# A change to a kernel

A Trainium2 kernel in raw Bass. Each change is traced through the code before it is run; then its result is given, and at the end why.

## The inputs

From the reference program:

~~~python
D_MODEL = 2048
BATCH = 1
SEQ = 256
DEPTH = 1
HEAD_DIM = 128
DIL_GROUPS = ((128, 1), (512, 4), (2048, 16))
HEADS_PER_DIL_GROUP = 4
N_HEADS_A = HEADS_PER_DIL_GROUP * len(DIL_GROUPS)
N_HEADS_B = 4
WIDTH_A = N_HEADS_A * HEAD_DIM
WIDTH_B = N_HEADS_B * HEAD_DIM
A_OUT = HEADS_PER_DIL_GROUP * HEAD_DIM
D_IN = 3 * WIDTH_A + 3 * WIDTH_B + 2 * D_MODEL
D_FF = 5632
CONV_WIDTH = 3
PLE_DIM = 256
BLOCK = 128
RMS_EPS = 1e-6
ALIBI_MAX = 8.0
N_Q_HEADS = 16
N_KV_HEADS = 2
HEAD_DIM_2 = 64
Q_PER_KV = N_Q_HEADS // N_KV_HEADS
WINDOW = 128
ATTN_WIDTH = N_Q_HEADS * HEAD_DIM_2
KV_WIDTH = N_KV_HEADS * HEAD_DIM_2
SSM_GROUP = 16
SSM_GROUPS = 32
SSM_WIDTH = SSM_GROUP * SSM_GROUPS
SSM_STATE = 64
DT_MIN = 0.001
DT_MAX = 0.1
IN_COLS = ATTN_WIDTH + 2 * KV_WIDTH + SSM_WIDTH + 2 * D_MODEL
NEG_BIG = -1e30
_drawn_inputs = setup_inputs
def setup_inputs(seed=0):
    out = dict(first_inputs(seed))
    for name, value in second_inputs(seed + 1).items():
        if name != "x":
            out[name + "_2"] = value
    return out
def setup_inputs(seed=0):
    import zlib
    import numpy as np
    out = dict(_drawn_inputs(seed))
    spreads = {}
    factors = {'conv_b': 6.741,
     'attn_norm_g_2': 8.0,
     'b_in_2': 8.0,
     'attn_sinks_2': 8.0,
     'ssm_a_re_2': 64.0,
     'ssm_a_im_2': 64.0,
     'ssm_log_dt_2': 64.0,
     'ssm_b_re_2': 64.0,
     'ssm_b_im_2': 64.0,
     'ssm_c_re_2': 64.0,
     'ssm_c_im_2': 64.0,
     'b_glu_2': 8.0,
     'ffn_norm_g_2': 5.733,
     'conv_b_2': 8.0,
     'final_norm_g_2': 7.775}
    for name, (base, spread) in spreads.items():
        noise = np.random.default_rng([zlib.crc32(name.encode()), seed]).standard_normal(out[name].shape)
        drawn = base * np.exp(spread * noise) if base else spread * noise
        out[name] = __import__('jax').numpy.asarray(drawn.astype(out[name].dtype))
    for name, factor in factors.items():
        out[name] = (out[name] * factor).astype(out[name].dtype)
    return out
~~~

## The kernel

This version passes the check below. Parts that the changes do not touch are left out, as marked.

~~~python
import math
from contextlib import ExitStack
import numpy as np
import concourse.bass as bass
from concourse import mybir
F32 = mybir.dt.float32
F32R = mybir.dt.float32r
I32 = mybir.dt.int32
ALU = mybir.AluOpType
ACT = mybir.ActivationFunctionType
AX = mybir.AxisListType
P = 128
TOK = 256
D = 2048
DT = D // P
FF = 5632
FT = FF // P
EPS = 1e-6
NEG = -1e30
PIECE_KT = 4
GROUP = 256
RING = 4
CROSSED = ((0, 0), (1, 0), (0, 1), (1, 1), (0, 2), (0, 3), (1, 2), (1, 3))
ACROSS = tuple((s, j) for j in range(4) for s in range(2))
DILATIONS = (1, 4, 16)
QA, KA, VA, QB, KB, VB, GATE_A, GATE_B = 0, 12, 24, 36, 40, 44, 48, 64
HEADS_A, HEADS_B = 12, 4
HEADS_2, KV_2, HD_2 = 16, 2, 64
Q2, K2, V2, U2, GATE_AT, GATE_SSM, PROJ2 = 0, 8, 9, 10, 14, 30, 46
STATE_TILES, STATE_BLOCK, STATE_RING = 16, 4, 4
ORDER_2 = [U2, U2 + 2, K2] + list(range(Q2, K2, 2)) + list(range(GATE_AT, PROJ2, 2))
LEAD = 4
# ... lines 33 to 36 left out
def which(place, count, n):
    return [u for u in range(count) if place(u) == n]
BLK = 384
TAB = {"dist0": (0, BLK), "dist1": (BLK, BLK), "dist2": (2 * BLK, BLK), "penb": (3 * BLK, BLK),
       "distw": (4 * BLK, BLK),
       "tri": (5 * BLK, P), "ident": (5 * BLK + P, P), "ones": (5 * BLK + 2 * P, P)}
TAB_COLS = 5 * BLK + 3 * P
SIN, COS, NEG_SIN = 0, 1, 2
STATE_IM, STATE_RE = 0, 1
# ... lines 46 to 53 left out
PAR_COLS = _at
class Stage:
    def __init__(self, name, slots, bodies, x, x_ready, evac):
        self.name, self.slots, self.bodies = name, slots, bodies
        self.x, self.x_ready, self.evac = x, x_ready, evac
        self.crossed, self.spare, self.late, self.hi_first = (), None, {}, None
        self.written_out = 1
        self.pieces = [-(-kt // PIECE_KT) for _, _, kt, _ in slots]
        self.ppb = sum(self.pieces)
        assert self.ppb % RING == 0
    def walk(self, first):
        crossed = self.crossed if first else ()
        return list(crossed) + [(s, j) for s, n in enumerate(self.pieces) for j in range(n) if (s, j) not in crossed]
    def through(self, i, s):
        if isinstance(i, int) and i == 0:
            return max(n for n, (at, _) in enumerate(self.walk(True)) if at == s) + 1
        return i * self.ppb + sum(self.pieces[:s + 1])
def place(stages):
    piece = group = 0
    done = {"act": 0, "dve": 0}
    owner, before, last = [], [], {}
# ... lines 75 to 86 left out
        st.owner, st.before = owner, before
    return piece, group
def build(nc, a, out):
    with ExitStack() as ctx:
        def sb(name, shape, dt=F32, scope=ctx):
            return scope.enter_context(nc.sbuf_tensor(name, shape, dt))
        def sem(name):
            return ctx.enter_context(nc.semaphore(name))
        hT = sb("hT", [P, DT, TOK])
        with ExitStack() as scope:
            m2T = sb("m2T", [P, DT, TOK], scope=scope)
        act_hi = sb("act_hi", [P, DT, TOK], F32R)
        act_lo = sb("act_lo", [P, DT, TOK], F32R)
        w_raw = sb("w_raw", [P, RING, PIECE_KT, GROUP])
# ... lines 101 to 114 left out
        eps, one = small_c[:, 0:1], small_c[:, 1:2]
        def table(name):
            at, n = TAB[name]
            return tab[:, at:at + n]
        def param(name, j):
            return par[:, PAR[name][0] + j:PAR[name][0] + j + 1]
        def param_at(name, j):
            return par[:, bass.ds(PAR[name][0] + j, 1)]
        ident, ones, tri = table("ident"), table("ones"), table("tri")
        def over(kept, *buffers):
            with ExitStack() as scope:
                if kept:
                    sb(f"skip{len(names)}", [P, kept], scope=scope)
                names.append(kept)
                return [sb(*b, scope=scope) for b in buffers]
        names = []
        T = TOK
# ... lines 132 to 157 left out
        bank = [ctx.enter_context(nc.psum_tensor(f"bank{i}", [P, 512], F32)) for i in range(2)]
        ps_a = [ctx.enter_context(nc.psum_tensor(f"ps_a{i}", [P, 512], F32)) for i in range(2)]
        ps_t = [ctx.enter_context(nc.psum_tensor(f"ps_t{i}", [P, 512], F32)) for i in range(2)]
        ps_o = ctx.enter_context(nc.psum_tensor("ps_o", [P, 512], F32))
        ps_n = ctx.enter_context(nc.psum_tensor("ps_n", [P, 512], F32))
# ... lines 163 to 168 left out
        piece_used = sem("piece_used")
# ... lines 170 to 197 left out
        def cols(w, kt, x0, step, at=0):
            return (a[w], lambda i: i * (step // G * P) + at // G * P, kt, x0)
        def main_x(first):
            return lambda j: (split_ready, first + j + 1)
        act_x, f_x, p_x = (act_hi, act_lo), (f_hi, f_lo), (p_hi, p_lo)
        G = GROUP
        SPLIT = {}
# ... lines 205 to 249 left out
        def bodies(eng, st, body):
            for i in range(st.written_out):
                body(i, i == 0)
            if st.bodies > st.written_out:
                with eng.Fori(st.written_out, st.bodies) as i:
                    body(i, False)
        def bank_of(st, i, s):
            if st.spare and isinstance(i, int) and i == 0 and s < 2:
                return st.spare[s]
            return bank[(st.group0 + s) % 2]
# ... lines 260 to 281 left out
                def states(n):
                    for m in which(lambda m: at_state(m) - 2 if m >= STATE_RING else 6 + m // 2, STATE_TILES, n):
                        if m >= STATE_RING:
                            sp.wait_ge(x_used, m - STATE_RING + 1)
                        else:
                            sp.wait_ge(ple_used, 8)
                        sp.dma_start(bc_pad[:, m % STATE_RING, :, :], a["bc_pad"][:, m, :, :]
                                     ).then_inc(bc_landed[m % STATE_RING], 16)
# ... lines 290 to 321 left out
        def _(pe):
            def mm(o, l, r, start, stop):
                return pe.matmul(o, l, r, start=start, stop=stop, skip_group_check=True)
            def stream(st, beside=None):
                xh, xl = st.x
                def body(i, first):
                    for at, (s, j) in enumerate(st.walk(first)):
                        _, _, kt, x0 = st.slots[s]
                        ps = bank_of(st, i, s)
                        if j == 0 and isinstance(i, int):
                            before = st.before[st.group0 + i * len(st.slots) + s]
                            if before is not None:
                                eng, n = st.owner[before]
                                pe.wait_ge(evacuated[eng], n)
                        elif j == 0:
                            pe.wait_ge(evacuated[st.evac], st.evac0 + i * len(st.slots) + s - 1)
                        q = st.piece0 + i * st.ppb + at
                        k = at % RING
                        n = min(PIECE_KT, kt - j * PIECE_KT)
                        if first and s == 0 and st.hi_first is not None:
                            pe.wait_ge(hi_ready, q + 1)
                            for t in range(n):
                                if t % 2 == 0:
                                    pe.wait_ge(x_hi_ready, st.hi_first + 2 * j + t // 2 + 1)
                                for c in range(2):
                                    mm(ps[:, c * TOK:(c + 1) * TOK], w_hi[:, k, t, c * P:(c + 1) * P],
                                       xh[:, x0 + j * PIECE_KT + t, :], j == 0 and t == 0 and c == 0, False)
                            pe.wait_ge(lo_ready, q + 1)
                            for t in range(n):
                                for c in range(2):
                                    mm(ps[:, c * TOK:(c + 1) * TOK], w_lo[:, k, t, c * P:(c + 1) * P],
                                       xh[:, x0 + j * PIECE_KT + t, :], False, False)
                            pe.wait_ge(*st.x_ready(j))
                            for t in range(n):
                                for c in range(2):
                                    last = mm(ps[:, c * TOK:(c + 1) * TOK], w_hi[:, k, t, c * P:(c + 1) * P],
                                              xl[:, x0 + j * PIECE_KT + t, :], False, j == st.pieces[s] - 1 and t == n - 1)
                            last.then_inc(piece_used, 1)
                            if beside:
                                beside(at)
                            continue
                        if first and s == 0 and st.x_ready:
                            pe.wait_ge(*st.x_ready(j))
                        pe.wait_ge(hi_ready, q + 1)
                        for t in range(n):
                            x = x0 + j * PIECE_KT + t
                            for c in range(2):
                                o = ps[:, c * TOK:(c + 1) * TOK]
                                w = w_hi[:, k, t, c * P:(c + 1) * P]
                                mm(o, w, xh[:, x, :], j == 0 and t == 0 and c == 0, False)
                                mm(o, w, xl[:, x, :], False, False)
                        pe.wait_ge(lo_ready, q + 1)
                        for t in range(n):
                            x = x0 + j * PIECE_KT + t
                            for c in range(2):
                                last = mm(ps[:, c * TOK:(c + 1) * TOK], w_lo[:, k, t, c * P:(c + 1) * P],
                                          xh[:, x, :], False, j == st.pieces[s] - 1 and t == n - 1)
                        last.then_inc(piece_used, 1)
                        if isinstance(i, int) and beside:
                            beside(i * st.ppb + at)
                bodies(pe, st, body)
            def sum_squares(n):
                if n == 0:
                    pe.wait_ge(tab_landed, 16)
                if n == 2:
                    pe.wait_ge(quarters_added, 1)
                    mm(ps_n[:, 0:TOK], ones, eT[:, 0, :], True, False)
                    mm(ps_n[:, 0:TOK], ones, eT[:, 1, :], False, True).then_inc(sum_ready, 1)
                    return
                pe.wait_ge(sq_used, 8 * pooled(n) + 7)
                mm(ps_n[:, 0:TOK], ones, sq_sum(n)[:, 0, :], True, False)
                mm(ps_n[:, 0:TOK], ones, sq_sum(n)[:, 1, :], False, False)
                pe.wait_ge(sq_ready, 8 * pooled(n) + 8)
                mm(ps_n[:, 0:TOK], ones, sq_slot(n, 1)[:, 0, :], False, False)
                mm(ps_n[:, 0:TOK], ones, sq_slot(n, 1)[:, 1, :], False, True).then_inc(sum_ready, 1)
            def sums_beside(n):
                return lambda piece: sum_squares(n) if piece == {0: 7, 2: 9, 5: 3}[n] else None
            def turn_values(n):
                tile = (VA + 2 * n) if n < HEADS_A // 2 else VB + 2 * n - HEADS_A
                if n >= 2:
                    pe.wait_ge(v_kept, n - 1)
                for t in range(4):
                    last = pe.transpose(ps_t[n % 2][:, t * P:(t + 1) * P],
                                        proj1[:, tile + t // 2, (t % 2) * P:(t % 2) * P + P], ident)
                last.then_inc(v_turned, 1)
            def mixer_1(n):
                if n == 4:
                    pe.wait_ge(evacuated["dve"], st_mix.evac0)
                if n in (4, 5, 6):
                    turn_values(2 * n - 8)
                    turn_values(2 * n - 7)
                for u in which(at_unit, 8, n):
                    h, qt = u // 2, u % 2
                    if u:
                        pe.wait_ge(sc_read, u)
                    keys = P * (qt + 1)
                    for g in range(3):
                        o = ps_a[g // 2][:, (g % 2) * keys:(g % 2) * keys + keys]
                        last = mm(o, proj1[:, QA + 4 * g + h, qt * P:qt * P + P],
                                  proj1[:, KA + 4 * g + h, 0:keys], g != 1, g != 0)
                    last.then_inc(sc_ready, 1)
                for u in which(lambda u: at_unit(u) + 4, 8, n):
                    pe.wait_ge(p_norm, u + 1)
                    if u == 0:
                        pe.wait_ge(v_kept, 6)
                    for b in range(3 * (u % 2 + 1)):
                        last = pe.transpose(ps_t[b // 4][:, (b % 4) * P:(b % 4) * P + P],
                                            s_buf[:, u % 2, b * P:(b + 1) * P], ident)
                    last.then_inc(p_turned, 1)
                for u in which(lambda u: at_unit(u) + 6, 8, n):
                    h, qt = u // 2, u % 2
                    pe.wait_ge(pt_kept, u + 1)
                    if u:
                        pe.wait_ge(o_kept, u)
                    for b in range(3 * (qt + 1)):
                        g, kt = b // (qt + 1), b % (qt + 1)
                        last = mm(ps_o[:, 0:P], proj1[:, VA + 4 * g + h, kt * P:kt * P + P],
                                  pT_buf[:, b * P:(b + 1) * P], b == 0, b == 3 * (qt + 1) - 1)
                    last.then_inc(o_ready, 1)
                if n == at_stick(0) - 1:
                    pe.wait_ge(pt_kept, 8)
                    turn_values(6)
                    turn_values(7)
                for h in which(lambda h: at_stick(h) + 6, HEADS_B, n):
                    pe.wait_ge(w_ready, h + 1)
                    if h == 0:
                        pe.wait_ge(o_kept, 8)
                    else:
                        pe.wait_ge(ob_kept, h)
                    v = proj1[:, VB + h, :]
                    mm(ps_o[:, 0:TOK], v[:, 0:P], t_b[:, 0:TOK], True, False)
                    mm(ps_o[:, P:TOK], v[:, P:TOK], t_b[:, TOK:BLK], False, True).then_inc(ob_ready, 1)
                for h in which(at_stick, HEADS_B, n):
                    if h == 0:
                        pe.wait_ge(sc_read, 8)
                    q, k = proj1[:, QB + h, :], proj1[:, KB + h, :]
                    mm(ps_a[0][:, 0:TOK], k[:, 0:P], q, True, True)
                    mm(ps_a[0][:, TOK:BLK], k[:, P:TOK], q[:, P:TOK], False, True).then_inc(zb_ready, 1)
                for h in which(lambda h: at_stick(h) + 4, HEADS_B, n):
                    pe.wait_ge(sp_ready, h + 1)
                    if h == 0:
                        pe.wait_ge(v_kept, 8)
                    mm(ps_t[0][:, 0:TOK], tri, sp_b[:, 0:TOK], True, False)
                    mm(ps_t[0][:, P:TOK], ones, sp_b[:, TOK:BLK], False, True)
                    mm(ps_t[0][:, TOK:BLK], tri, sp_b[:, TOK:BLK], False, True).then_inc(cum_ready, 1)
            def mixer_2(n):
                if n == 3:
                    sum_squares(4)
                for m in which(at_state, STATE_TILES, n):
                    if m % 8 == 0:
                        pe.wait_ge(biased_ready, m // 8 + 1)
                    pe.wait_ge(bc_landed[m % STATE_RING], 16 * (m // STATE_RING + 1))
                    if m >= 2:
                        pe.wait_ge(v_read, m - 1)
                    u = proj2[:, U2 + m // STATE_BLOCK, :]
                    mm(ps_a[m % 2][:, 0:TOK], bc_pad[:, m % STATE_RING, 0, :], u, True, True)
                    mm(ps_a[m % 2][:, TOK:], bc_pad[:, m % STATE_RING, 1, :], u, False, True).then_inc(v_ready, 1)
                for m in which(lambda m: at_state(m) + 6, STATE_TILES, n):
                    k = m % STATE_BLOCK
                    if k == 0 and m:
                        pe.wait_ge(y_kept, m // STATE_BLOCK)
                    pe.wait_ge(x_ready, m + 1)
                    pe.wait_ge(x_im_ready, m + 1)
                    mm(ps_o[:, 0:TOK], cz[:, m % 2, 0, :], xs[:, m % 2, 0, :], k == 0, False)
                    mm(ps_o[:, 0:TOK], cz[:, m % 2, 1, :], xs[:, m % 2, 1, :], False, k == 3).then_inc(x_used, 1)
                if n == at_head(0) - 4:
                    pe.wait_ge(biased_ready, 3)
                    for t in range(2):
                        last = pe.transpose(ps_t[0][:, t * P:(t + 1) * P], proj2[:, V2, t * P:(t + 1) * P], ident)
                    last.then_inc(v_turned, 1)
                for h in which(at_head, HEADS_2, n):
                    if h == 0:
                        pe.wait_ge(pad_ready, 1)
                    else:
                        pe.wait_ge(sc_read, 8 + h)
                    pe.wait_ge(biased_ready, 4 + h // 4)
                    j, half = h // (HEADS_2 // KV_2), h % 2
                    q, k = proj2[:, Q2 + h // 2, :], kpad[:, j, half, :]
                    mm(ps_t[0][:, 0:P], q[:, 0:P], k[:, 0:P], True, True)
                    mm(ps_t[0][:, P:BLK], q[:, P:TOK], k, False, True).then_inc(sc_ready, 1)
                for h in which(lambda h: at_head(h) + 5, HEADS_2, n):
                    pe.wait_ge(p_norm, 8 + h + 1)
                    for b in range(3):
                        last = pe.transpose(ps_t[1][:, b * P:(b + 1) * P], s2_buf[:, h % 2, b * P:(b + 1) * P], ident)
                    last.then_inc(p_turned, 1)
                for h in which(lambda h: at_head(h) + 7, HEADS_2, n):
                    j, half = h // (HEADS_2 // KV_2), h % 2
                    if h == 0:
                        pe.wait_ge(pad_ready, 2)
                    pe.wait_ge(pt_kept, 8 + h + 1)
                    if half == 0 and h:
                        pe.wait_ge(o_kept, 8 + h // 2)
                    mm(ps_n[:, 0:P], vpad[:, j, half, 0, :], pT2_buf[:, 0:P], half == 0, half == 1)
                    mm(ps_n[:, P:TOK], vpad[:, j, half, 0, :], pT2_buf[:, P:2 * P], False, False)
                    last = mm(ps_n[:, P:TOK], vpad[:, j, half, 1, :], pT2_buf[:, 2 * P:BLK], False, half == 1)
                    if half:
                        last.then_inc(o_ready, 1)
            pe.wait_ge(zeros, 1)
            for _ in range(12):
                mm(ps_n[:, 0:TOK], rstd[:, 0:P], rstd[:, :], True, True)
            stream(st_in, sums_beside(0))
            stream(st_mix, mixer_1)
            stream(st_rest)
            stream(st_branch)
            stream(st_out)
            sum_squares(1)
            stream(st_up, sums_beside(2))
            stream(st_down)
            stream(st_ple, lambda piece: sum_squares(3) if piece == 0 else None)
            stream(st_gate)
            stream(st_in2, mixer_2)
            stream(st_in2b)
            stream(st_glu)
            stream(st_in2c)
            stream(st_branch2)
            stream(st_out2)
            stream(st_up2, sums_beside(5))
            stream(st_down2)
            sum_squares(6)
        @block.scalar
        def _(act):
            def hi(st):
                def piece(i, j, s):
                    q = st.piece0 + i * st.ppb + j
                    k = j % RING
                    n = min(PIECE_KT, st.slots[s][2])
                    act.wait_ge(raw_landed[k], 16 * (st.piece0 // RING + j // RING + 1) + i * (16 * st.ppb // RING))
                    if not (isinstance(i, int) and q < RING):
                        act.wait_ge(piece_used, q - RING + 1)
                    act.activation(w_hi[:, k, 0:n, :], w_raw[:, k, 0:n, :], ACT.Copy).then_inc(hi_ready, 1)
                return piece
            def ahead(st, pieces):
                for at in pieces:
                    hi(st)(0, at, st.walk(True)[at][0])
            def stream(st, epilogue=None, beside=None, carried=None, carry_at=None, ahead=0, late=None):
                return with_epilogue(act, st, hi(st), epilogue, beside, carried, carry_at, ahead, late)
            def whole(st, i, s):
                act.wait_ge(piece_used, st.piece0 + st.through(i, s))
            def square(n, j, k, src):
                if not (n == 0 and isinstance(j, int) and j < 2):
                    act.wait_ge(sq_used, 8 * pooled(n) + j - 1)
                act.activation(sq_slot(n, k), src, ACT.Square).then_inc(sq_ready, 1)
            def copy_to(st, dst, norm=None):
                def ep(i, s):
                    whole(st, i, s)
                    pair = i * len(st.slots) + s
                    ps = bank_of(st, i, s)[:, :].rearrange("p (c t) -> p c t", c=2)
                    if norm is not None:
                        square(norm, pair, s % 2, ps)
                    act.activation(dst[:, bass.ds(2 * pair, 2), :], ps, ACT.Copy).then_inc(evacuated["act"], 1)
                return ep
            def square_residual(st, n, done, done0):
                def ep(i, s):
                    pair = i * len(st.slots) + s
                    act.wait_ge(done, done0 + pair + 1)
                    square(n, pair, s % 2, hT[:, bass.ds(2 * pair, 2), :])
                return ep
            def root(n):
                act.wait_ge(sum_ready, n + 1)
                act.activation(rstd[:, :], ps_n[:, 0:TOK], ACT.Sqrt, bias=eps[:, 0:1],
                               scale=1.0 / D).then_inc(std_ready, 1)
            def round_up(n, c):
                ready, st, gain = {0: ((x_landed[c], 16), st_in, "g_mix_pre"),
                                   2: ((resid_ready, 2 * c + 1), st_up, "g_ffn_pre"),
                                   3: ((resid_ready, 8 + 2 * c + 2), st_gate, None),
                                   4: ((ple_used, 2 * c + 2), st_in2, "attn_norm_g_2"),
                                   5: ((evacuated["dve"], st_out2.evac0 + 2 * c + 2), st_up2, "ffn_norm_g_2")}[n]
                act.wait_ge(*ready)
                if n == 0 and c == 0:
                    act.wait_ge(first_landed, 16)
                if n in (4, 5):
                    act.wait_ge(piece_used, st.piece0 - 3 + c)
                elif n:
                    act.wait_ge(piece_used, (st_down if n == 3 else st).piece0)
                if gain is None:
                    act.activation(act_hi[:, 4 * c:4 * c + 4, :], hT[:, 4 * c:4 * c + 4, :], ACT.Copy).then_inc(x_hi_ready, 2)
                    return
                for t in range(4 * c, 4 * c + 4):
                    if n == 2 and t == 4 * c + 2:
                        act.wait_ge(resid_ready, 2 * c + 2)
                    last = act.activation(act_hi[:, t, :], hT[:, t, :], ACT.Copy, scale=param(gain, t))
                    if t % 2:
                        last.then_inc(x_hi_ready, 1)
            def norm_beside(n):
                def beside(piece):
                    if piece < 4:
                        round_up(n, piece)
                    if n == 2 and piece < 4 or n == 0 and 4 <= piece < 8:
                        for j in (2 * (piece % 4), 2 * (piece % 4) + 1):
                            square(n, j, j % 2, hT[:, 2 * j:2 * j + 2, :])
                    if piece == (7 if n else 11):
                        root(n)
                return beside
            def open_gates(st):
                def ep(i, s):
                    n = (st.group0 - st_mix.group0) + i * len(st.slots) + s
                    if st is st_mix and s < 6:
                        return
                    act.wait_ge(evacuated["dve"], st_mix.evac0 + n + 1)
                    x = proj1[:, bass.ds(QB + 2 * n, 2), :]
                    act.activation(x, x, ACT.Tanh, scale=0.5).then_inc(gates_open, 1)
                return ep
            def add_bias(st):
                def ep(i, s):
                    tile = ORDER_2[{st_in2: 0, st_in2b: 20, st_in2c: 21}[st] + s]
                    gate = tile >= GATE_AT
                    act.wait_ge(evacuated["dve"], st.evac0 + s + 1)
                    for c in range(2):
                        x = proj2[:, tile + c, :]
                        if gate:
                            last = act.activation(x, x, ACT.Tanh, scale=0.5, bias=half_bias(tile + c - GATE_AT))
                        else:
                            last = act.activation(x, x, ACT.Identity, bias=param("b_in_2", tile + c))
                    last.then_inc(biased_ready, 1)
                return ep
            def mixer_1(n):
                scale = 1.0 / math.sqrt(P)
                for p in which(lambda p: LEAD + 4 + p // 2 if p < 6 else at_stick(0) + LEAD - 1, 8, n):
                    tile = (VA + 2 * p) if p < HEADS_A // 2 else VB + 2 * p - HEADS_A
                    act.wait_ge(v_turned, p + 1)
                    act.activation(proj1[:, tile:tile + 2, :], ps_t[p % 2][:, :].rearrange("p (c t) -> p c t", c=2),
                                   ACT.Copy).then_inc(v_kept, 1)
                for u in which(lambda u: at_unit(u) + LEAD + 1, 8, n):
                    k = 3 * P * (u % 2 + 1)
                    act.wait_ge(s_max, u + 1)
                    act.activation(s_buf[:, u % 2, 0:k], s_buf[:, u % 2, 0:k], ACT.Exp,
                                   bias=small[:, 8 + u % 2:9 + u % 2], scale=scale,
                                   accum_out=small[:, 16 + u % 2:17 + u % 2]).then_inc(p_exp, 1)
                for u in which(lambda u: at_unit(u) + LEAD + 3, 8, n):
                    k = 3 * P * (u % 2 + 1)
                    act.wait_ge(recip_ready, u + 1)
                    act.activation(s_buf[:, u % 2, 0:k], s_buf[:, u % 2, 0:k], ACT.Copy,
                                   scale=small[:, 24 + u % 2:25 + u % 2]).then_inc(p_norm, 1)
                for u in which(lambda u: at_unit(u) + LEAD + 5, 8, n):
                    k = 3 * P * (u % 2 + 1)
                    act.wait_ge(p_turned, u + 1)
                    if k > 512:
                        act.activation(pT_buf[:, 512:k], ps_t[1][:, 0:k - 512], ACT.Copy)
                    act.activation(pT_buf[:, 0:min(k, 512)], ps_t[0][:, 0:min(k, 512)], ACT.Copy).then_inc(pt_kept, 1)
                for u in which(lambda u: at_unit(u) + LEAD + 7, 8, n):
                    act.wait_ge(o_ready, u + 1)
                    act.activation(proj1[:, QA + u // 2, (u % 2) * P:(u % 2) * P + P], ps_o[:, 0:P],
                                   ACT.Copy).then_inc(o_kept, 1)
                for h in which(lambda h: at_stick(h) + LEAD + 6, HEADS_B, n):
                    act.wait_ge(ob_ready, h + 1)
                    act.activation(proj1[:, QB + h, :], ps_o[:, 0:TOK], ACT.Copy).then_inc(ob_kept, 1)
                for h in which(lambda h: at_stick(h) + LEAD + 1, HEADS_B, n):
                    act.wait_ge(zb_abs, h + 1)
                    act.activation(l_b[:, :], t_b[:, :], ACT.Exp, scale=-1.0)
                    act.drain()
                    act.activation(l_b[:, :], l_b[:, :], ACT.Ln, bias=one[:, 0:1]).then_inc(zb_log, 1)
                for h in which(lambda h: at_stick(h) + LEAD + 5, HEADS_B, n):
                    act.wait_ge(lw_ready, h + 1)
                    act.activation(t_b[:, :], lw_b[:, :], ACT.Exp).then_inc(w_ready, 1)
            def mixer_2(n, last_ple):
                if n < 4:
                    round_up(4, n)
                if n == 2:
                    last_ple()
                if n == 3:
                    square(4, 7, 1, hT[:, 14:16, :])
                if n == 7:
                    root(4)
                    act.preload_act_table(ACT.Exp)
                for m in which(lambda m: at_state(m) + LEAD - 1, STATE_TILES, n):
                    if m == 0:
                        act.wait_ge(turns_ready, 1)
                    act.wait_ge(rot_ready, m + 1)
                    act.activation(rot[:, m % 2, NEG_SIN, :], rot[:, m % 2, SIN, :], ACT.Copy,
                                   scale=-1.0).then_inc(negated, 1)
                    act.wait_ge(bc_landed[m % STATE_RING], 16 * (m // STATE_RING + 1))
                    if m >= 2:
                        act.wait_ge(x_used, m - 1)
                    if m >= 2:
                        act.wait_ge(x_im_ready, m - 1)
                    col = lambda i: ssm[:, i, m:m + 1]
                    c_re, c_im = bc_pad[:, m % STATE_RING, 2, :], bc_pad[:, m % STATE_RING, 3, :]
                    act.activation(cz[:, m % 2, 0, :], c_re, ACT.Copy, scale=col(5))
                    act.activation(cz[:, m % 2, 1, :], c_re, ACT.Copy, scale=col(8))
                    act.activation(cz_t[:, m % 2, 0, :], c_im, ACT.Copy, scale=col(6))
                    act.activation(cz_t[:, m % 2, 1, :], c_im, ACT.Copy, scale=col(5)).then_inc(out_scaled, 1)
                for h in which(lambda h: at_head(h) + LEAD + 1, HEADS_2, n):
                    act.wait_ge(s_max, 8 + h + 1)
                    b = s2_buf[:, h % 2, :]
                    o = 16 * (h % 2)
                    act.activation(small2[:, o + 4:o + 6], small2[:, o:o + 2], ACT.Exp, bias=param("attn_sinks_2", h))
                    act.activation(b[:, 0:P], b[:, 0:P], ACT.Exp, bias=small2[:, o:o + 1], scale=HD_2 ** -0.5,
                                   accum_out=small2[:, o + 2:o + 3])
                    act.activation(b[:, P:BLK], b[:, P:BLK], ACT.Exp, bias=small2[:, o + 1:o + 2], scale=HD_2 ** -0.5,
                                   accum_out=small2[:, o + 3:o + 4]).then_inc(p_exp, 1)
                for h in which(lambda h: at_head(h) + LEAD + 6, HEADS_2, n):
                    act.wait_ge(p_turned, 8 + h + 1)
                    act.activation(pT2_buf, ps_t[1][:, 0:BLK], ACT.Copy).then_inc(pt_kept, 1)
                for h in which(lambda h: at_head(h) + LEAD + 3, HEADS_2, n):
                    b, o = s2_buf[:, h % 2, :], 16 * (h % 2)
                    act.wait_ge(recip_ready, 8 + h + 1)
                    act.activation(b[:, 0:P], b[:, 0:P], ACT.Copy, scale=small2[:, o + 10:o + 11])
                    act.activation(b[:, P:BLK], b[:, P:BLK], ACT.Copy, scale=small2[:, o + 11:o + 12]).then_inc(p_norm, 1)
                for h in which(lambda h: at_head(h) + LEAD + 8, HEADS_2, n):
                    if h % 2:
                        act.wait_ge(o_ready, 8 + h // 2 + 1)
                        act.activation(proj2[:, Q2 + h // 2, :], ps_n[:, 0:TOK], ACT.Copy).then_inc(o_kept, 1)
            def gelu_gate(st, base, func):
                def ep(i, s):
                    if s == 0:
                        return
                    act.wait_ge(evacuated["dve"], st.evac0 + 2 * i + 1)
                    if not (isinstance(i, int) and base + i == 0):
                        act.wait_ge(f_ready, base + i)
                    act.activation(gate_g[:, :, :], gate_y[:, :, :], func).then_inc(gate_act, 1)
                return ep
# ... lines 733 to 748 left out
            def beside_up(piece):
                if piece in (5, 7):
                    round_up(2, (piece - 1) // 2)
                if piece in (7, 8):
                    for c in (2 * piece - 14, 2 * piece - 13):
                        x = slice(4 * c, 4 * c + 4)
                        act.activation(eT[:, x, :], hT[:, x, :], ACT.Square).then_inc(quarter_squared, 1)
                if piece == 13:
                    root(2)
# ... lines 758 to 770 left out
            def ple(i, s):
                whole(st_gate, i, s)
                n = i * 2 + s
                if not (isinstance(i, int) and n == 0):
                    act.wait_ge(ple_used, n)
                act.activation(sg[:, :, :], bank_of(st_gate, i, s)[:, :].rearrange("p (c t) -> p c t", c=2),
                               ACT.Sigmoid).then_inc(evacuated["act"], 1)
                if s or not isinstance(i, int) or i:
                    square(4, n - 1, (s - 1) % 2, hT[:, bass.ds(2 * n - 2, 2), :])
# ... lines 780 to 783 left out
            def last_bias():
                bias(0, 18)
                bias(0, 19)
# ... lines 787 to 790 left out
            def glu(i, s):
                whole(st_glu, i, s)
                dst, func = (glu_v, ACT.Identity) if s < 2 else (glu_g, ACT.Sigmoid)
                for c in range(2):
                    last = act.activation(dst[:, 2 * (s % 2) + c, :],
                                          bank_of(st_glu, i, s)[:, c * TOK:(c + 1) * TOK],
                                          func, bias=param("b_glu_2", 2 * s + c))
                last.then_inc(evacuated["act"], 1)
# ... lines 799 to 808 left out
        def _(dve):
            def lo(st):
                def piece(i, j, s):
                    q = st.piece0 + i * st.ppb + j
                    k = j % RING
                    n = min(PIECE_KT, st.slots[s][2])
                    dve.wait_ge(hi_ready, q + 1)
                    dve.tensor_tensor(w_lo[:, k, 0:n, :], w_raw[:, k, 0:n, :], w_hi[:, k, 0:n, :].bitcast(F32),
                                      ALU.subtract).then_inc(lo_ready, 1)
                return piece
            def ahead(st, pieces):
                for at in pieces:
                    lo(st)(0, at, st.walk(True)[at][0])
            def stream(st, epilogue=None, beside=None, carried=None, carry_at=None, ahead=0):
                return with_epilogue(dve, st, lo(st), epilogue, beside, carried, carry_at, ahead)
            def whole(st, i, s):
                dve.wait_ge(piece_used, st.piece0 + st.through(i, s))
            def split(src, hi, lo):
                dve.tensor_copy(hi, src)
                dve.drain()
                return dve.tensor_tensor(lo, src, hi.bitcast(F32), ALU.subtract)
            def root(n):
                dve.wait_ge(std_ready, n + 1)
                dve.reciprocal(rstd[:, :], rstd[:, :])
                dve.drain()
            over_tokens = rstd[:, :].unsqueeze(1).to_broadcast([P, 2, TOK])
            def round_off(n, c):
                dve.wait_ge(x_hi_ready, {0: 0, 2: 8, 3: 16, 4: 24, 5: 32}[n] + 2 * c + 2)
                gain = {0: "g_mix_pre", 2: "g_ffn_pre", 3: None, 4: "attn_norm_g_2", 5: "ffn_norm_g_2"}[n]
                if gain is None:
                    x = slice(4 * c, 4 * c + 4)
                    dve.tensor_tensor(act_lo[:, x, :], hT[:, x, :], act_hi[:, x, :].bitcast(F32),
                                      ALU.subtract).then_inc(split_ready, 1)
                    return
                for t in range(4 * c, 4 * c + 4):
                    last = dve.scalar_tensor_tensor(out=act_lo[:, t, :], in0=hT[:, t, :], scalar=param(gain, t),
                                                    in1=act_hi[:, t, :].bitcast(F32), op0=ALU.mult, op1=ALU.subtract)
                last.then_inc(split_ready, 1)
            def round_off_beside(n, ahead=None):
                def beside(piece):
                    if piece < 3:
                        if ahead and piece < 2:
                            ahead(piece + 2)
                        round_off(n, piece + 1)
                    if piece == 7 and n != 3:
                        root(n)
                return beside
            def normed(src, n, c, parts=1):
                k = 4 // parts
                over = rstd[:, :].unsqueeze(1).to_broadcast([P, k, TOK])
                for at in range(0, 4, k):
                    x, t = slice(4 * c + at, 4 * c + at + k), tmp[:, c % 2, at:at + k, :]
                    dve.wait_ge(gained, 8 * n + 2 * c + (at + k) // 2)
                    dve.tensor_tensor(t, src[:, x, :], over, ALU.mult)
                    dve.drain()
                    dve.tensor_tensor(hT[:, x, :], hT[:, x, :], t, ALU.add).then_inc(resid_ready, k // 2)
            def scaled_to(st, dst, pair0=0):
                def ep(i, s):
                    whole(st, i, s)
                    t = (pair0 + i * len(st.slots) + s) * 2
                    dve.tensor_tensor(dst[:, bass.ds(t, 2), :],
                                      bank_of(st, i, s)[:, :].rearrange("p (c t) -> p c t", c=2),
                                      over_tokens, ALU.mult).then_inc(evacuated["dve"], 1)
                return ep
            def mixer_1(n):
                scale = 1.0 / math.sqrt(P)
                for u in which(lambda u: at_unit(u) + LEAD, 8, n):
# ... lines 876 to 881 left out
                    for g in range(3):
                        slope = 2.0 ** (-8.0 * (4 * g + h + 1) / HEADS_A)
                        last = dve.scalar_tensor_tensor(
                            out=s_buf[:, u % 2, g * keys:(g + 1) * keys],
                            in0=table(f"dist{g}")[:, c0:c0 + keys], scalar=-slope / scale,
                            in1=ps_a[g // 2][:, (g % 2) * keys:(g % 2) * keys + keys], op0=ALU.mult, op1=ALU.add)
                    last.then_inc(sc_read, 1)
# ... lines 889 to 896 left out
                for h in which(lambda h: at_stick(h) + LEAD, HEADS_B, n):
                    dve.wait_ge(zb_ready, h + 1)
                    dve.scalar_tensor_tensor(out=z_b[:, :], in0=ps_a[0][:, 0:BLK], scalar=scale,
                                             in1=table("penb"), op0=ALU.mult, op1=ALU.add)
                    dve.drain()
                    dve.scalar_tensor_tensor(out=t_b[:, :], in0=z_b[:, :], scalar=-1.0, in1=z_b[:, :],
# ... lines 903 to 910 left out
            MAG, ZR, ZI, NZR, NZI, POW = 1, 5, 6, 7, 8, 14
# ... lines 912 to 916 left out
                def ts(o, x, s1, s2, op0, op1=None):
                    dve.tensor_scalar(o, x, s1, s2, op0, op1) if op1 is not None else dve.tensor_scalar(o, x, s1, None, op0)
                    dve.drain()
                def tt(o, x, y, op):
                    dve.tensor_tensor(o, x, y, op)
                    dve.drain()
                def stt(o, x, s, y, op0, op1):
                    dve.scalar_tensor_tensor(out=o, in0=x, scalar=s, in1=y, op0=op0, op1=op1)
                    dve.drain()
# ... lines 926 to 1017 left out
            def mixer_2(n):
# ... lines 1019 to 1030 left out
                for b in which(lambda b: at_state(STATE_BLOCK * b + 3) + LEAD + 6, 4, n):
                    dve.wait_ge(x_used, STATE_BLOCK * b + 4)
                    u = proj2[:, U2 + b, :]
                    dve.scalar_tensor_tensor(out=u, in0=u, scalar=param("ssm_d_2", b), in1=ps_o[:, 0:TOK],
                                             op0=ALU.mult, op1=ALU.add).then_inc(y_kept, 1)
                if n == 6:
# ... lines 1037 to 1054 left out
                for h in which(lambda h: at_head(h) + LEAD, HEADS_2, n):
# ... lines 1056 to 1059 left out
                    if h >= 2:
                        dve.wait_ge(p_turned, 8 + h - 1)
                    dve.scalar_tensor_tensor(out=b, in0=table("distw"), scalar=-slope * HD_2 ** 0.5, in1=ps_t[0][:, 0:BLK],
                                             op0=ALU.mult, op1=ALU.add).then_inc(sc_read, 1)
                    dve.drain()
# ... lines 1065 to 1102 left out
            def gated_sum(st, proj, gate0, gate1, open_gate, opened):
                n_pair = len(st.slots) // 2
                def ep(i, s):
# ... lines 1106 to 1114 left out
                    if s % 2:
                        dve.drain()
                        dve.tensor_tensor(g0, g0, g1, ALU.add)
                        dve.drain()
                        hi, lo = act_hi[:, bass.ds(t, 2), :], act_lo[:, bass.ds(t, 2), :]
                        dve.tensor_scalar(hi, g0, 0.5, None, ALU.mult)
                        dve.drain()
# ... lines 1122 to 1126 left out
            def conv(dst, ps, w, b, tile, half_tiles):
                for c in range(2):
                    x, y = ps[:, c * TOK:(c + 1) * TOK], dst[:, c, :]
                    dve.tensor_scalar(y, x, param_at(w, 2 * half_tiles + tile + c), param_at(b, tile + c), ALU.mult, ALU.add)
                for back in (1, 2):
                    dve.drain()
                    for c in range(2):
                        x, y = ps[:, c * TOK:(c + 1) * TOK - back], dst[:, c, back:]
                        last = dve.scalar_tensor_tensor(out=y, in0=x, scalar=param_at(w, (2 - back) * half_tiles + tile + c),
                                                        in1=y, op0=ALU.mult, op1=ALU.add)
                return last
            def scaled_pairs(st, at):
                def ep(i, s):
                    whole(st, i, s)
                    t = ORDER_2[at + s]
                    dve.tensor_tensor(proj2[:, t:t + 2, :], bank_of(st, i, s)[:, :].rearrange("p (c t) -> p c t", c=2),
                                      over_tokens, ALU.mult).then_inc(evacuated["dve"], 1)
                return ep
# ... lines 1145 to 1168 left out
            def add_to_residual(st):
                def ep(i, s):
                    whole(st, i, s)
                    h = hT[:, bass.ds((i * len(st.slots) + s) * 2, 2), :]
                    dve.tensor_tensor(h, h, bank_of(st, i, s)[:, :].rearrange("p (c t) -> p c t", c=2),
                                      ALU.add).then_inc(evacuated["dve"], 1)
                return ep
            def ple(i, s):
                n = i * 2 + s
                dve.wait_ge(evacuated["act"], st_gate.evac0 + n + 1)
                h = hT[:, bass.ds(2 * n, 2), :]
                dve.tensor_tensor(sg[:, :, :], sg[:, :, :], eT[:, bass.ds(2 * n, 2), :], ALU.mult)
                dve.drain()
                dve.tensor_tensor(h, h, sg[:, :, :], ALU.add).then_inc(ple_used, 1)
# ... lines 1183 to 1187 left out
            def beside_in(piece):
                if 1 <= piece < 4:
                    round_off(0, piece)
                if piece == 11:
                    root(0)
# ... lines 1193 to 1213 left out
            def beside_up(piece):
# ... lines 1215 to 1230 left out
                if piece == 13:
                    root(2)
            last = stream(st_up, ffn(st_up, 0, "conv_w", "conv_b", 2 * FT, True), beside_up, ahead=4)
            def beside_down(n):
                if n == 4:
                    dve.wait_ge(p_landed, 16)
                    dve.drain()
                    split(pT[:, :, :], p_hi[:, :, :], p_lo[:, :, :]).then_inc(split_ready, 1)
                if n in (8, 16, 24, 32):
                    discretize(n // 8 - 1)
            last = stream(st_down, None, beside_down, last)
            def fed(c):
                normed(m2T, 1, c)
            def beside_ple(piece):
                if piece == 4:
                    root(3)
                if piece == 6:
                    fed(0)
# ... lines 1249 to 1251 left out
            def beside_gate(piece):
                if piece == 0:
                    fed(1)
                if piece == 1:
                    round_off(3, 1)
                if piece == 2:
                    fed(2)
                if piece == 3:
                    round_off(3, 2)
                    fed(3)
                if piece == 5:
                    round_off(3, 3)
# ... lines 1264 to 1268 left out
            def beside_glu(piece):
                if piece in (1, 3):
                    c = piece // 2
                    if c == 0:
                        dve.wait_ge(o_kept, 16)
                    split(proj2[:, Q2 + 4 * c:Q2 + 4 * c + 4, :], x2_hi[:, 4 * c:4 * c + 4, :],
                          x2_lo[:, 4 * c:4 * c + 4, :]).then_inc(split_ready, 1)
            stream(st_glu, None, beside_glu, last)
            def gate_glu(piece):
                if piece == 2:
                    dve.wait_ge(evacuated["act"], st_glu.evac0 + 4)
                    dve.tensor_tensor(glu_v[:, :, :], glu_v[:, :, :], glu_g[:, :, :], ALU.mult)
                    dve.drain()
                    split(glu_v[:, :, :], x2_hi[:, 12:16, :], x2_lo[:, 12:16, :]).then_inc(split_ready, 1)
# ... lines 1283 to 1285 left out
            def up_beside(piece):
                if piece < 4:
                    round_off(5, piece)
                if piece == 2:
                    last_out()
                    dve.drain()
                if piece == 7:
                    root(5)
# ... lines 1294 to 1319 left out
            def rotations(n):
                both = [P, 2, 16, 16]
                fine_sin, fine_cos = (turns[:, i, 0, n, :].unsqueeze(1).unsqueeze(1).to_broadcast(both) for i in (SIN, COS))
                coarse = turns[:, :, 1, n, :].unsqueeze(3).to_broadcast(both)
                sin_cos, t = rot[:, n % 2, SIN:COS + 1, :], turn_t[:, :, :]
                pool.drain()
                pool.tensor_tensor(sin_cos.rearrange("p i (a b) -> p i a b", b=16), coarse, fine_cos, ALU.mult)
                pool.tensor_tensor(t.rearrange("p i (a b) -> p i a b", b=16), coarse, fine_sin, ALU.mult)
                pool.drain()
                s, c = rot[:, n % 2, SIN, :], rot[:, n % 2, COS, :]
                pool.tensor_tensor(c, c, t[:, SIN, :], ALU.subtract)
                pool.tensor_tensor(s, s, t[:, COS, :], ALU.add).then_inc(rot_ready, 1)
# ... lines 1332 to 1344 left out
            def add_gained(n, src, gain, st):
                def scale(j):
                    pool.wait_ge(evacuated["act"], st.evac0 + j + 1)
                    for t in (2 * j, 2 * j + 1):
                        last = pool.tensor_scalar(src[:, t, :], src[:, t, :], param(gain, t), None, ALU.mult)
                    last.then_inc(gained, 1)
                add_squares(n, scale)
# ... lines 1352 to 1365 left out
def tables():
# ... lines 1367 to 1370 left out
    def put(name, v):
        at, n = TAB[name]
        t[:, at:at + n] = v
    for g, dil in enumerate(DILATIONS):
        put(f"dist{g}", np.where((d >= 0) & (d % dil == 0) & (d <= P * dil), d, -NEG))
    put("distw", np.where((d >= 0) & (d < P), d, -NEG))
    key = np.concatenate([np.zeros(TOK, int), np.full(P, P)])[None, :] + np.arange(P)[:, None]
    qry = np.concatenate([np.arange(TOK), P + np.arange(P)])[None, :]
    put("penb", np.where(key < qry, 0, NEG))
    put("tri", np.arange(P)[:, None] >= np.arange(P)[None, :])
    put("ident", np.eye(P))
    put("ones", 1)
    return t
def params(v):
    t = np.zeros((P, PAR_COLS), np.float32)
    def put(name, x, rows=1):
        at, n = PAR[name]
        t[:, at:at + n] = np.asarray(x).reshape(rows * n // rows, P).T
# ... lines 1389 to 1397 left out
def padded(v):
    bc = np.zeros((P, STATE_TILES, 4, P), np.float32)
    for i, part in enumerate(("re", "im")):
        vb, vc = np.asarray(v[f"ssm_b_{part}_2"])[0], np.asarray(v[f"ssm_c_{part}_2"])[0]
        for g in range(32):
            ch, st = slice(16 * (g % 8), 16 * (g % 8) + 16), slice(64 * (g % 2), 64 * (g % 2) + 64)
            bc[ch, g // 2, i, st] = vb[g].T
            bc[st, g // 2, 2 + i, ch] = vc[g].T
    return bc
def grouped(w):
    rows, n = w.shape
    return np.ascontiguousarray(w.reshape(rows // P, P, n // GROUP, GROUP).transpose(2, 1, 0, 3)).reshape(
        n // GROUP * P, rows // P * GROUP)
WEIGHTS = ["w_in", "w_branch_a", "w_branch_b", "w_out", "w_up", "w_down", "w_ple_in", "w_ple_gate",
           "w_in_2", "w_glu_2", "w_branch_attn_2", "w_branch_ssm_2", "w_out_2", "w_up_2", "w_down_2"]
def kernel(**inputs):
    import concourse.bacc as bacc
    from concourse.bass_utils import run_bass_kernel_spmd
    def turned(x, tiles):
        return np.ascontiguousarray(np.asarray(x).reshape(TOK, tiles, P).transpose(2, 1, 0))
# ... lines 1418 to 1422 left out
    a = {k: nc.dram_tensor(f"in_{k}", v.shape, mybir.dt.from_np(v.dtype), kind="ExternalInput").ap()
         for k, v in arrays.items()}
    out = nc.dram_tensor("out_T", (P, DT, TOK), F32, kind="ExternalOutput").ap()
# ... lines 1426 to 1430 left out
~~~

## The check

Each version is built for the chip and then run in the instruction-level simulator with its race detector on. The run must end, and the outputs must be finite and agree with the reference within bounds. A version can fail by a data race, a semaphore race, a deadlock, NaN or inf, wrong values, a read of memory that it has not written, or a refusal by the build. The simulator fills memory that was never written with NaN and refuses most reads of bytes that still belong to an earlier tile.

## Change 1, to the kernel above

~~~diff
--- before.py
+++ after.py
@@ -525,6 +525,8 @@
             stream(st_branch)
             stream(st_out)
             sum_squares(1)
+            for _ in range(10):
+                mm(ps_o[:, 0:TOK], ones, table("distw")[:, 0:TOK], True, True)
             stream(st_up, sums_beside(2))
             stream(st_down)
             stream(st_ple, lambda piece: sum_squares(3) if piece == 0 else None)
~~~

### Trace

1. The diff has one hunk, in the PE program. Between `sum_squares(1)` and `stream(st_up, sums_beside(2))` it adds ten calls `mm(ps_o[:, 0:TOK], ones, table("distw")[:, 0:TOK], True, True)`. They write columns 0..255 of `ps_o`, and read `ones` (tab columns 2176..2303) and `distw` (columns 1536..1791). No semaphore is waited on or incremented, and nothing is allocated.

2. Operand check. `ones` is [128,128] and the moving slice is [128,256], both from `tab`. The output is 256 fp32 = 1 KiB of a 2 KiB bank, starting at partition 0. `sum_squares` already passes `ones` as the stationary operand with a 256-column output. `distw` is `BLK` = 384 wide, so `0:TOK` stays inside its entry. The PE writes only PSUM. The operands are legal.

3. Are the table bytes written and visible before trip 0? At n == 0, `sum_squares` does `pe.wait_ge(tab_landed, 16)`, which is reached through `sums_beside(0)` at piece 7 of `st_in`. The PE waits for the full increment of 16 there, long before this point. `tables()` fills the region by `put("distw", np.where((d >= 0) & (d < P), d, -NEG))`. `mixer_2` still reads it later as `table("distw")`, so its contents must stay intact. Concurrent readers of `tab` do not conflict with a read.

4. Can the values overflow? `-NEG` is 1e30. A column sum over 128 partitions with weights of 1 is at most about 1.28e32, below fp32's 3.4e38. Would ten repeats add up? Each has start=True, so trip 0, trip 4 and trip 9 each clear the written bits and overwrite. The result stays at most 1.28e32, with no inf or NaN.

5. Who last read `ps_o` before the new writes? In `mixer_1`, ACT reads it with `act.activation(proj1[:, QA + u // 2, ...], ps_o[:, 0:P], ACT.Copy).then_inc(o_kept, 1)`, then in the `QB + h` copy that increments `ob_kept`. The PE itself waits `ob_kept` only up to 3 (for h=3), so the last read, h=3, has no direct wait. Is it left open?

6. The stage order gives the path. ACT issues that copy during `st_mix`. The PE then passes `st_rest`, `st_branch` and `st_out`, each with `pe.wait_ge(hi_ready, q + 1)`, and `sum_squares(1)` waits `sq_ready` at `8 * pooled(1) + 8`. Both semaphores are incremented by later ACT instructions. The Trainium skill states that ACT's queue is strict FIFO, and the increments sit on the activations themselves, so they fire at completion. The h=3 read is therefore finished before the first added matmul.

7. Could `ps_o` be a `spare` bank of a stage? The assignments of `spare` are among the left-out lines. Suppose it serves `st_out`: `bank_of` returns it only for i=0, s<2, that is pairs 0 and 1. `copy_to` squares and then copies each pair on ACT, and pair 7's square is later in that queue, so the `sq_ready` wait orders both reads before the new writes. If it serves `st_branch`, the DVE evacuation precedes the split data that `st_out` needs, though `gated_sum` is partly left out. If it serves `st_up`, the new writes come before the stream's own start=True write on the same PE. The skill says MATMULs start and complete in program order.

8. Who next takes `ps_o`? In the printed code it is `mixer_2`, `mm(ps_o[:, 0:TOK], cz[:, m % 2, 0, :], xs[:, m % 2, 0, :], k == 0, False)`. At m=0, k is 0, so start=True replaces every dummy value in columns 0..255. DVE reads `ps_o` only after `x_used` reaches 4, at b=0. No dummy value reaches a consumer.

9. Are neighbouring accumulation groups hurt? `sum_squares(1)` ended its group in `ps_n`, a separate tensor of a full 2 KiB bank. ACT's `root(1)` may read `ps_n` while the dummies run, but those write another bank. A start=True clears only the bank × quadrants it writes. An open group in `ps_o` is not possible: stick head 3 closed with stop=True in `st_mix`.

10. Could the added work upset waiting? The ten calls consume nothing from `piece_used`, `hi_ready` or `evacuated`, and every count stays the same. `sum_ready` is attached to the matmul before them, so ACT's root is released as before. The PE merely reaches `st_up` later, and its producers are throttled by `piece_used` waits.

11. Weighing: the riskiest access is the first write to `ps_o` after ACT's last copy; the `sq_ready` wait in `sum_squares(1)` closes it through ACT's in-order queue. The small remaining doubt is the unseen use of spare banks and the hidden helpers. The printed lines forecast a clean run, with the dummies acting only as PE filler.

Verdict before the run: it passes the check (chance of passing: 95 in 100).

### Result

The version passed the check. It also gave the right result on a Trainium2 chip.

## Why change 1 passed

A near version failed with a data race:

~~~text
RaceCondition: Single-core race (core 0)
WRITE(act_hi) without proper synchronization with prior op READ(act_hi) which is PE instruction #5178, but this WRITE is only synchronized with PE instructions through #5168.
Prior Instruction I-5975 :  PE Matmult out=[dt.float32@ps_o_set:[[512, 128], [1, 256]]] in=[dt.float32@act_hi_set:[[4096, 128], [1, 256]], dt.float32@tab_set+2176:[[2304, 128], [1, 128]]] start_tensor_calc=True stop_tensor_calc=True tile_size=(128, 128) tile_position=(0, 0) 
[cut]
~~~

From that version to this one:

~~~diff
--- before.py
+++ after.py
@@ -527,5 +527,5 @@
             sum_squares(1)
             for _ in range(10):
-                mm(ps_o[:, 0:TOK], ones, act_hi[:, 0, :].bitcast(F32), True, True)
+                mm(ps_o[:, 0:TOK], ones, table("distw")[:, 0:TOK], True, True)
             stream(st_up, sums_beside(2))
             stream(st_down)
~~~

The ten added matmuls have no `then_inc`, and they follow the matmul that increments `sum_ready`. A wait on that increment, or on a `piece_used` count from `st_out`, therefore does not cover them. They are safe only if no other engine's next conflicting access can go ahead before a later PE increment shows them finished.

The table operand meets that condition. `tab` is ready after `pe.wait_ge(tab_landed, 16)`, no printed line rewrites the `ones` and `distw` columns afterwards, and `mixer_2` still reads `table("distw")`. The output `ps_o` is next written, in printed code, by PE itself with `k == 0` as start.

The near version read `act_hi[:, 0, :]` instead. The message puts the unsynchronised read at PE #5178, with the write ordered only through #5168. The gap is ten, the number of added matmuls, so #5168 is likely the last matmul of `sum_squares(1)`.

The writer is not named. It is likely ACT's `act.activation(act_hi[:, t, :], ...)` in `round_up(2, 0)`, whose printed waits are `act.wait_ge(*ready)` on `resid_ready` and `act.wait_ge(piece_used, (st_down if n == 3 else st).piece0)`. The rule comes from the message: a compute engine's overwrite must be synchronised with every earlier read of those bytes by another engine. Replacing the operand removes that pair. The stated chip result was right.

The trace in hindsight. The decision rests on step 3 (a loaded table that is still needed later), steps 5 and 6 (ACT's last `ps_o` copy before the new writes) and step 8 (PE's own start=True write next). Recounted: `ones` is columns 2176 to 2303, the `distw` slice is 1536 to 1791, and 128 × 1e30 is 1.28e32.

The trace is thin on the reverse hazard. It never asks outright which engine next writes the bytes that the unsignalled matmuls read, which is what broke the near version; step 3 answers it only through the later reader.

Step 7 rested on the left-out `spare` assignments and guessed which stage uses `copy_to`; step 6 used `pooled`, whose definition is not printed. The pass shows no race for those in the simulator.

To carry over. When matmuls without a semaphore increment are added after the last signalled one, find the next writer of every operand and the next reader or writer of the output; an activation buffer about to be refilled without a wait for a later PE increment is exposed, while a table with no later writer is not.
